# A change to a kernel

A Trainium2 kernel in Tile. Each change is traced through the code before it is run; then its result is given, and at the end why.

## The inputs

From the reference program:

~~~python
D_MODEL = 1024
BATCH = 1
SEQ = 512
DEPTH = 1
DEC_BATCH = 8
DEC_SEQ = 8
PAST_LEN = 1024
PAGE_SIZE = 128
N_META = 16
MIX_W = D_MODEL
S5_W = MIX_W // 2
S5_GROUP = 16
S5_GROUPS = S5_W // S5_GROUP
S5_STATE = 64
MLA_HEADS = 4
QK_NOPE = 128
QK_ROPE = 64
V_HEAD = 128
Q_RANK = 384
KV_RANK = 256
D_FF = 256 * ((8 * D_MODEL // 3 + 255) // 256)
CONV_W = 3
ROPE_BASE = 10000.0
Q_BLOCK = 128
EPS = 1e-6
IN_W = S5_W + Q_RANK + KV_RANK + QK_ROPE
ATTN_SCALE = 1.0 / math.sqrt(QK_NOPE + QK_ROPE)
N_PAGES = PAST_LEN // PAGE_SIZE
N_POOL = (DEC_BATCH * N_PAGES * 5) // 4
kernel_name = "hymba_s5_mla_convffn_step"
F32 = jnp.float32
~~~

The reference program's inputs, by name, type and shape:

~~~text
x_prompt: float32 [1, 512, 1024]
x_sample: float32 [8, 8, 1024]
cache_ckv: float32 [1, 80, 128, 256]
cache_kr: float32 [1, 80, 128, 64]
state_s5_re: float32 [1, 8, 32, 64]
state_s5_im: float32 [1, 8, 32, 64]
state_conv: float32 [1, 8, 2, 2816]
page_table: int32 [8, 8]
meta_tokens: float32 [16, 1024]
g_mix: float32 [1, 1024]
w_in: float32 [1, 1024, 1216]
g_q: float32 [1, 384]
w_uq: float32 [1, 384, 768]
g_kv: float32 [1, 256]
w_uk: float32 [1, 256, 4, 128]
w_uv: float32 [1, 256, 4, 128]
s5_a_re: float32 [1, 32, 64]
s5_a_im: float32 [1, 32, 64]
s5_log_dt: float32 [1, 32]
s5_b_re: float32 [1, 32, 64, 16]
s5_b_im: float32 [1, 32, 64, 16]
s5_c_re: float32 [1, 32, 16, 64]
s5_c_im: float32 [1, 32, 16, 64]
s5_d: float32 [1, 512]
w_glu: float32 [1, 512, 512]
w_out: float32 [1, 1024, 1024]
g_ffn: float32 [1, 1024]
w_gate: float32 [1, 1024, 2816]
w_up: float32 [1, 1024, 2816]
conv_w: float32 [1, 3, 2816]
conv_b: float32 [1, 2816]
w_down: float32 [1, 2816, 1024]
g_final: float32 [1024]
~~~

## The kernel

This version passes the check below. Parts that the changes do not touch are left out, as marked.

~~~python
import math
import re
from contextlib import ExitStack, nullcontext
import numpy as np
import concourse.bass as bass
import concourse.tile as tile
from concourse import mybir
F32 = mybir.dt.float32
F32R = mybir.dt.float32r
I32 = mybir.dt.int32
AF = mybir.ActivationFunctionType
ALU = mybir.AluOpType
PSUM = bass.MemoryType.PSUM
DRAM = bass.MemoryType.DRAM
ADD, SUB, MUL = ALU.add, ALU.subtract, ALU.mult
AX = mybir.AxisListType.X
D = 1024
NMETA = 16
NP = 528
NS = 64
NT = NP + NS
S5W = 512
G = 32
# ... lines 24 to 40 left out
TL = NMETA - 2
NL, NPL = NT - TL, NP - TL
NU, NPU = NT - NMETA, NP - NMETA
UH = ((0, 0, 296), (1, 296, NT))
HL = ((0, 0, 290), (1, 290, NL))
# ... lines 46 to 64 left out
def _consts():
# ... lines 66 to 68 left out
    r, c, rnd = np.arange(128)[:, None, None], np.arange(64)[None, None, :], np.arange(2)[None, :, None]
    smask = np.where((c // 8 == 4 * rnd + r // 32) & (c % 8 <= r % 8), 0.0, -1e30).astype(np.float32)
# ... lines 71 to 84 left out
def _layout(a):
    a = {n: np.asarray(v) for n, v in a.items()}
    c, rope = _consts()
    cat, tr = np.concatenate, np.transpose
    perm = np.arange(S5W).reshape(4, 8, H5).transpose(0, 2, 1).reshape(-1)
    def blocks(w, n=128):
        k = w.shape[0] // 128
        return w.reshape(k, 128, -1, n).transpose(2, 1, 0, 3)
    halves = lambda w: tr(w.reshape(16, 128))
    i16 = (np.arange(128)[:, None] % 16 == np.arange(16)[None, :]).astype(np.float32)
    rows = lambda w: w.reshape(-1, 128).T
    c["c_small"] = cat([rows(a["conv_w"]), rows(a["conv_b"]), rows(a["g_ffn"]), rows(a["s5_d"]), rows(a["g_q"]), rows(a["g_mix"]),
                        halves(a["s5_a_re"]), halves(a["s5_a_im"]), halves(np.repeat(a["s5_log_dt"].reshape(G, 1), P5, 1)), i16], 1)
    b = [a[n].reshape(16, 128, H5).transpose(1, 0, 2) for n in ("s5_b_re", "s5_b_im")]
    ct = [a[n].reshape(16, 2, H5, P5).transpose(1, 3, 0, 2).reshape(128, 16, H5) for n in ("s5_c_re", "s5_c_im")]
    c["c_s5"] = np.stack([np.stack(b, 1), np.stack(ct, 1)], 1)
    c["c_h0"] = np.stack([a[n].reshape(8, 16, 128).transpose(2, 0, 1) for n in ("state_s5_re", "state_s5_im")], 1).reshape(128, 256)
    c["c_p1"] = cat([np.broadcast_to(a["g_kv"].reshape(1, KVR), (128, KVR)), rope], 1)
    x = cat([a["meta_tokens"], a["x_prompt"][0], a["x_sample"].reshape(NS, D)], 0)
    c["xT"] = x.T.reshape(8, 128, NT).transpose(1, 0, 2)
    c["xrow"] = cat([x, np.zeros((640 - NT, D), np.float32)], 0).reshape(5, 128, D).transpose(1, 0, 2)
    c["b_in"] = blocks(a["w_in"][0][:, cat([perm, np.arange(S5W, S5W + QR)])])
    c["b_kv"] = blocks(a["w_in"][0][:, S5W + QR:], 320)[0]
    uq = a["w_uq"][0].reshape(QR, HEADS, DN + DR)
    rot = lambda h: uq[:, h:h + 2, DN:].reshape(QR, 2 * DR)
    c["b_uq"] = np.stack([blocks(w)[0] for w in (rot(0), uq[:, 0, :DN], uq[:, 1, :DN], rot(2), uq[:, 2, :DN], uq[:, 3, :DN])])
    c["b_uk"], c["b_uv"] = (blocks(a[n][0].reshape(KVR, 512), 512)[0] for n in ("w_uk", "w_uv"))
    c["b_ukT"] = a["w_uk"][0].transpose(2, 1, 0)
    c["b_glu"] = blocks(a["w_glu"][0][perm][:, perm])
    c["b_out"] = blocks(a["w_out"][0][cat([perm, np.arange(S5W, D)])])
    c["b_gate"], c["b_up"] = (blocks(a[n][0]) for n in ("w_gate", "w_up"))
    f = 0
    for i, n in enumerate(KN["chunks"]):
        c[f"b_down{i}"] = blocks(a["w_down"][0][128 * f:128 * (f + n)])
# ... lines 119 to 134 stand in the diff
BANKS = dict(A=4736, B=4736, C=2112, D=4096, E=6272, F=5152, G=7264, H=4096, J=2352)
class Banks:
    def __init__(self, pool):
        self.pool, self.used = pool, {}
        self.tile, self.dt = {}, {}
    def get(self, name, shape, dt, bank, at):
        n = int(np.prod(shape))
        size = -(-n // 8) * 8
        assert name not in self.used and at + size <= BANKS[bank], name
        live = {m: r for m, (b, *r) in self.used.items() if b == bank}
        if self.dt.get(bank) is not dt:
            assert not live, (name, live)
            self.tile[bank], self.dt[bank] = self.pool.tile([128, BANKS[bank]], dt, tag=bank, name=f"bank{bank}"), dt
        for m, (a, b) in live.items():
            assert b <= at or at + size <= a, (name, at, size, m, a, b)
        self.used[name] = (bank, at, at + size)
        t = self.tile[bank][:, at:at + n]
        if len(shape) > 1:
            ax = "abcdef"[:len(shape)]
            t = t.rearrange(f"p ({' '.join(ax)}) -> p {' '.join(ax)}", **{c: d for c, d in zip(ax[1:], shape[1:])})
        return t
    def free(self, n, bank, at):
        return all(b != bank or z <= at or at + n <= a for b, a, z in self.used.values())
    def rows(self, name, n, dt, *places):
        return Rows([(self.get(f"{name}_{i}", [m, n], dt, b, at), m) for i, (b, at, m) in enumerate(places)])
    def put(self, *names):
        for n in names:
            for m in [m for m in self.used if m == n or re.fullmatch(rf"{n}_\d", m)]:
                del self.used[m]
class Rows:
    def __init__(self, parts):
        self.at = [(t, i) for t, m in parts for i in range(m)]
# ... lines 167 to 175 left out
class Weights:
    def __init__(self, k, items):
        self.k, self.items = k, items
        self.raw, self.parts = {}, {}
        self.li = self.si = self.ti = 0
    def fill(self):
        ring = sum("at" not in self.items[i] for i in self.raw)
        while self.li < len(self.items) and (ring < 3 or "at" in self.items[self.li] or not self.items[self.li]["src"]):
# ... lines 184 to 188 left out
            if "at" in it:
                if not self.k.R.free(n, *it["at"]):
                    break
                raw = self.k.R.get(f"wraw{self.li}", [n], F32, *it["at"])
            else:
                raw = self.k.wpool.tile([128, 1024], F32, tag="raw", name="wraw")[:, :n]
                ring += 1
            if len(it["shape"]) == 2:
                raw = raw.rearrange("p (a b) -> p a b", a=it["shape"][0])
# ... lines 198 to 201 left out
    def split(self):
# ... lines 203 to 207 left out
        raw = it["raws"][0][1] if "raws" in it else None
# ... lines 209 to 212 left out
                h, l = (self.k.wtile(t, it["shape"]) for t in ("wh", "wl"))
# ... lines 214 to 217 left out
        for j, _ in it.pop("raws", ()):
# ... lines 219 to 223 left out
    def take(self, ahead=1):
        while self.si < min(len(self.items), self.ti + 1 + ahead):
            self.split()
        self.fill()
        self.ti += 1
        return self.parts.pop(self.ti - 1)
# ... lines 230 to 237 left out
def priority(name):
    def deco(f):
        def g(self, *args):
            with self.pri(name):
                return f(self, *args)
        return g
    return deco
class K:
    def __init__(self, tc, A, ctx):
        self.tc, self.nc, self.A = tc, tc.nc, A
        self.cpool = ctx.enter_context(tc.tile_pool(name="const", bufs=1))
        self.apool = ctx.enter_context(tc.tile_pool(name="arena", bufs=1))
        self.wpool = ctx.enter_context(tc.tile_pool(name="w", bufs=3))
        self.spool = ctx.enter_context(tc.tile_pool(name="small", bufs=2))
        self.s5p = ctx.enter_context(tc.tile_pool(name="s5p", bufs=1))
        self.psum = ctx.enter_context(tc.tile_pool(name="ps", bufs=1, space=PSUM))
        self.dram = ctx.enter_context(tc.tile_pool(name="dr", bufs=1, space=DRAM))
        self.R = Banks(self.apool)
# ... lines 256 to 260 left out
    def P(self, name, f):
        def g(*args):
            with self.pri(name):
                return f(*args)
        return g
    def after(self, a, b, sync=False):
        a, b = (getattr(i, "ins", i) for i in (a, b))
        c = mybir.DependencyClass
        self.tc.add_manual_dep(a, b.name, mybir.DependencyInfo(c.Sync if sync else c.NoSync, mybir.DependencyReason.DATA),
                               reason="order")
    def mm_ps(self):
        return Pair(lambda: self.psum.tile([128, 512], F32, tag="mm", bufs=KN["mmb"], name="mmp"))
    def tp_ps(self):
        return self.psum.tile([128, 512], F32, tag="tp", bufs=KN["tpb"], name="tpp")
    def bg_ps(self):
        return self.psum.tile([128, 512], F32, tag="bg" if KN["bgb"] else "tp", bufs=KN["bgb"] or KN["tpb"], name="bgp")
    def at(self, t):
        while self.now < t:
            yield 0.3
    def wtile(self, tag, shape, dt=F32R):
# ... lines 281 to 286 left out
    def tick(self):
        for f in list(self.flows):
            while f in self.flows and f[0] <= self.now:
                self.step(f)
# ... lines 291 to 307 left out
    def mm(self, out, lhsT, rhs, start, stop, **kw):
        self.nc.tensor.matmul(out, lhsT, rhs, start=start, stop=stop, **kw)
        n = int(np.prod(rhs.shape[1:]))
        self.now += max(n, 60) / 2400.0 * (1 if rhs.dtype == F32R else 4)
    def T(self, out, src):
        n = src.shape[0]
        self.nc.tensor.transpose(out, src, self.ident[:n, :n])
        self.now += 0.107
    def copy(self, dst, src, scale=1.0):
        self.nc.scalar.activation(dst, src, AF.Copy, scale=scale)
# ... lines 318 to 320 left out
        nc.vector.tensor_tensor(lo, src, hi, op=SUB)
# ... lines 322 to 340 left out
    def weights(self):
        A, R, nc, v = self.A, self.R, self.nc, self.nc.vector
        one = lambda src: (lambda raw: [(raw, src)])
# ... lines 344 to 347 left out
            def f(raw):
                self.split(raw, self.wc[:, 0, k0:k1], self.wc[:, 1, k0:k1])
            return f
        early = {3: ("C", 1024), 4: ("C", 0)}
# ... lines 352 to 378 left out
    def add_down(self, add, items, w, p, plan):
        src = lambda m: (lambda raw: [(raw, w[m])])
        vals, at = {}, {}
        def split(i, names, first):
            def f(_):
                W, V = self.W, vals.setdefault(i, {})
                if first:
                    r = [W.raw[m].rearrange("p (j s) c -> p s j c", s=2) for m in at[i][:2]]
                    V.update(A11=r[0][:, 0], A12=r[0][:, 1], A21=r[1][:, 0], A22=r[1][:, 1])
                    for n, c in enumerate(SUMS):
                        V[c] = self.dsum[-(i == 3)][:, n, :p]
                    for c, a, b, op in (("S1", "A21", "A22", ADD), ("S2", "S1", "A11", SUB), ("S4", "A12", "S2", SUB), ("S3", "A11", "A21", SUB)):
                        e = self.nc.gpsimd if KN["sume"][SUMS.index(c)] == "p" else self.nc.vector
                        e.tensor_tensor(V[c], V[a], V[b], op=op)
                h, l = (self.wtile(c, [2 * p, 128]) for c in ("wh", "wl"))
                out = {}
                for n, c in enumerate(names[:2]):
                    out[c] = h[:, p * n:p * n + p], l[:, p * n:p * n + p]
                if len(names) > 2:
                    a22 = self.a22[-(i == 3)]
                    out[names[2]] = a22[:, 0, :p], a22[:, 1, :p]
                for c in names:
                    self.split(V[c], *out[c])
                return out
            return f
        for i, names, _ in plan:
# ... lines 405 to 415 left out
    def startup(self):
        nc, A, R, v, cp, p = self.nc, self.A, self.R, self.nc.vector, self.cpool, self.nc.gpsimd
        S = nc.sync
# ... lines 419 to 422 left out
        self.W = W = self.weights()
        self.xh = R.get("xh", [8, NT], F32R, "A", 0)
        self.xl = R.get("xl", [8, NT], F32R, "B", 0)
        xr = R.get("x", [8, NT], F32, "G", 0)
# ... lines 427 to 455 left out
        self.st = cp.tile([128, 8, 5], F32, name="st")
        self.rx = cp.tile([128, 5], F32, name="rx")
        ps = self.bg_ps()
        for _ in range(KN["warm"]):
# ... lines 460 to 476 left out
        W.si = 2
# ... lines 478 to 484 left out
        st = self.st
# ... lines 486 to 499 left out
    def wfill(self, n):
        W, items = self.W, self.W.items
        W.items = items[:n]
        W.fill()
        W.items = items
# ... lines 505 to 517 left out
        nc, A, R, v, S = self.nc, self.A, self.R, self.nc.vector, self.nc.sync
        W = self.W
# ... lines 520 to 528 left out
        self.smask = self.cpool.tile([128, 2, 64], F32, name="smask")
        def evac(m):
            ps = self.ups.pop(m)
            for o, a, b in UH:
                v.tensor_tensor(us[:, m, ::-1, a // LC:b // LC].rearrange("p s c -> p c s"),
                                ps[:, o, :b - a].rearrange("p (c s) -> p c s", s=LC),
                                rxb[:, a:b].rearrange("p (c s) -> p c s", s=LC), op=MUL)
            S.dma_start(self.ud[m].rearrange("s p c -> p s c"), us[:, m])
            nc.gpsimd.dma_start(self.U[:, 8 * m:8 * m + 8].rearrange("p g c -> p (g c)"),
                        self.ud[m].rearrange("s (h g) c -> (s h) (g c)", g=8))
# ... lines 539 to 559 left out
        nc, R, v, W = self.nc, self.R, self.nc.vector, self.W
        cqh, cql = self.cqh, self.cql = R.get("cqh", [3, NL], F32R, "D", 0), R.get("cql", [3, NL], F32R, "D", 1776)
        acc, tmp = self.cpool.tile([128, NT], F32, name="zacc"), self.cpool.tile([128, 290], F32, name="ztmp")
        fq = self.cpool.tile([128, 4, 7], F32, name="fq")
        v.memset(fq[:, 0], 1.0)
        def evac(j, ps):
            g = self.gcol("q", j)
            for o, a, b in HL:
                p = ps[:, o, :b - a]
                self.copy(cqh[:, j, a:b], p, scale=g)
                v.scalar_tensor_tensor(cql[:, j, a:b], p, g, cqh[:, j, a:b], op0=MUL, op1=SUB)
                nc.scalar.activation(tmp[:, :b - a] if j else acc[:, TL + a:TL + b], p, AF.Square)
                if j:
                    nc.gpsimd.tensor_tensor(acc[:, TL + a:TL + b], acc[:, TL + a:TL + b], tmp[:, :b - a], op=ADD)
# ... lines 574 to 585 left out
        W.ti = 10
        self.zacc, self.ztmp = acc, tmp
# ... lines 588 to 599 left out
        ps = self.tp_ps()
# ... lines 601 to 612 left out
        self.fs, self.fn = fq[:, 2], fq[:, 3]
# ... lines 614 to 640 left out
        cs = [1.0 / math.factorial(j) for j in range(8)]
# ... lines 642 to 654 left out
    def s5_flow(self):
        nc, A, R, cp, sp, v, p = self.nc, self.A, self.R, self.cpool, self.s5p, self.nc.vector, self.nc.gpsimd
# ... lines 657 to 662 left out
        for _ in self.exp_acc(v, dt, ldt, NG, 0):
# ... lines 664 to 689 left out
        for _ in self.exp_acc(v, mag, m, NG, 1):
# ... lines 691 to 795 left out
        hc = self.ztmp[:, :256].rearrange("p (r b g) -> p r b g", r=2, b=8)
        self.copy(hc, hb[:, :, :, 75:83].rearrange("p g r b -> p r b g"))
        yield 0.7
        ps = self.bg_ps()
# ... lines 800 to 809 left out
    def w2_flow(self, eng, qs, at):
        R, pw, bb = self.R, self.pw, self.bb
        while not at and any(w in R.used for w in ("wraw3", "wraw4")):
            yield 0.2
        pt = R.get(f"w2pre{qs[0]}", [2, 2, 4, LC, H5], F32, "E" if at else "C", at)
        for q in qs:
            pre, tmp = pt[:, 0], pt[:, 1]
# ... lines 817 to 844 left out
        nc, A, R, v, p = self.nc, self.A, self.R, self.nc.vector, self.nc.gpsimd
# ... lines 846 to 849 left out
        self.cs = R.get("s5cs", [16, H5], F32, "J", 256)
# ... lines 851 to 900 left out
    def s5_out_flow(self):
        nc, R, S = self.nc, self.R, self.nc.sync
# ... lines 903 to 905 left out
        T = {}
# ... lines 907 to 943 left out
    def mla_phase(self):
        nc, A, R, v, sp, st, rope, S = (self.nc, self.A, self.R, self.nc.vector, self.spool, self.st, self.rope, self.nc.sync)
# ... lines 946 to 948 left out
        self.ckvS = cp.tile([128, 2, NS], F32, name="ckvS")
        self.krS = cp.tile([128, NS], F32, name="krS")
# ... lines 951 to 966 left out
        def inner2(i):
# ... lines 968 to 977 left out
            cs = rope[:n, i].rearrange("p (a j) -> p a j", a=2)
# ... lines 979 to 990 left out
        def inner_T(i):
# ... lines 992 to 1005 left out
            if i == 4:
                v.tensor_copy(self.ckvS, pb[:, :2, 16:80])
                v.tensor_copy(self.krS[:64], pb[:64, 2, 16:80])
        tokmm, inner, inner2, inner_T = (self.P(n, f) for n, f in (
            ("p_tokmm", tokmm), ("p_inner", inner), ("p_inner2", inner2), ("p_innerT", inner_T)))
        self.inner_T = inner_T
        S.dma_start(self.cmask, A["c_masks"][:, :128])
        S.dma_start(self.smask, A["c_masks"][:, 128:].rearrange("p (r c) -> p r c", r=2))
        for i in range(5):
# ... lines 1015 to 1018 left out
            if i == KN["zst"]:
                self.z_stats()
            if i in KN["wsp"]:
                self.W.split()
            self.tick()
        inner2(4)
        R.put("wc", "p1c")
    def sample_prep(self):
        nc, A, cp, v = self.nc, self.A, self.cpool, self.nc.vector
        pt = cp.tile([128, 8], I32, name="pt")
        blk = cp.tile([128, 1], I32, name="blk")
        self.idx = cp.tile([128, 8], I32, name="idx")
# ... lines 1031 to 1051 stand in the diff
        qr_ = [R.get(f"qr{p}", [3, NPL], F32R, "F", 2056 + 1544 * p) for p in range(2)]
        self.qh = lambda h: qn[h // 2][:, 0, h % 2]
        self.ql = lambda h: qn[h // 2][:, 1, h % 2]
        self.qa = lambda h: qr_[h // 2][:, h % 2]
        self.qrl = lambda p: qr_[p][:, 2]
        self.wukT = R.rows("wukT", 256, F32, ("E", 0, 2), ("H", 3392, 2))
# ... lines 1058 to 1063 stand in the diff
    @priority("p_qmm")
    def q_mm(self, w, ps, o):
        _, a, b = HL[o]
        t = slice(a, b)
        self.mm3(ps[:, o, :b - a], [(w[0][:, k], w[1][:, k], self.cqh[:, k, t], self.cql[:, k, t]) for k in range(3)])
    @priority("p_qrope")
    def q_rope(self, pair, ps):
        nc, v, rq = self.nc, self.nc.vector, self.rq
        qr = rq[:, 3]
        for o, c, d in HL:
            t, w = slice(c, d), d - c
            for g in range(4):
                d, s = rq[32 * g:32 * g + 32, 2, t], ps[32 * (g ^ 1):32 * (g ^ 1) + 32, o, :w]
                if KN["rog"][g] == "a":
                    self.copy(d, s)
# ... lines 1079 to 1081 left out
        nc.gpsimd.tensor_tensor(rq[:, 2], rq[:, 2], rq[:, 1], op=MUL)
        nc.gpsimd.tensor_tensor(qr, qr, rq[:, 2], op=ADD)
        for a in range(2):
            h = 2 * pair + a
            mine, other = slice(64 * a, 64 * a + 64), slice(64 - 64 * a, 128 - 64 * a)
            self.copy(self.qa(h)[mine], qr[mine, :NPL])
            self.copy(self.qa(h)[other], qr[mine, :NPL])
            v.tensor_tensor(self.qrl(pair)[mine], qr[mine, :NPL], self.qa(h)[mine], op=SUB)
            s = qr[mine, NPL:].rearrange("p (b t) -> p b t", b=8)
            self.copy(self.qrs[mine, :, h], s)
            v.tensor_copy(self.qrs[other, :, h], s)
        self.tick()
    @priority("p_qnope")
    def q_nope(self, h, ps):
        for o, a, b in HL:
            n = min(b, NPL) - a
            self.split(ps[:, o, :n], self.qh(h)[:, a:a + n], self.ql(h)[:, a:a + n])
        self.nc.vector.tensor_copy(self.qs[:, h], ps[:, 1, n:n + NS])
        self.tick()
    @priority("p_absorb")
    def absorb(self):
        v = self.nc.vector
        QL = self.QL = self.R.get("QL", [2, 8, 4, 8], F32, "H", 0)
        ps = self.tp_ps().rearrange("p (k h t) -> p k h t", k=2, h=4)
        for k in range(2):
            for h in range(4):
                self.mm(ps[:, k, h], self.wukT[:, h, 128 * k:128 * k + 128], self.qs[:, h], True, True)
        for k in range(2):
            v.tensor_copy(QL[:, k].rearrange("p b h t -> p h b t"), ps[:, k].rearrange("p h (b t) -> p h b t", b=8))
        self.R.put("wukT", "qs")
    def prompt_attn(self, hooks):
        nc, A, R, v, sp = self.nc, self.A, self.R, self.nc.vector, self.spool
        ukh, ukl = self.W.take()
        uvh, uvl = self.W.take(0)
        kk = R.get("kk", [2, 2, NP], F32R, "B", 0)
        vv = R.get("vv", [2, 5, 256], F32R, "B", 2112)
        pts = [R.get(n, [2012], F32R, "D", at) for n, at in (("pth", 0), ("ptl", 2016))]
# ... lines 1119 to 1134 left out
        S, st = {}, {}
# ... lines 1136 to 1143 left out
        def values(pair, i):
            ps = self.tp_ps().rearrange("p (i c) -> p i c", i=2)
            m = min(2, 5 - i)
            for j in range(m):
                t0 = 128 * (i + j)
                n = min(128, NP - t0)
                self.mm3(ps[:n, j], [(self.ckvh[:, k, t0:t0 + n], self.ckvl[:, k, t0:t0 + n],
                                      uvh[:, k, 256 * pair:256 * pair + 256], uvl[:, k, 256 * pair:256 * pair + 256])
                                     for k in range(2)])
            n = 128 if m == 2 else 16
            self.split(ps[:n, :m], vv[:n, 0, i:i + m], vv[:n, 1, i:i + m])
        def scores(h, i):
            u = units.index((h, i))
            q0, n = QT[i]
            kend = q0 + n
            kh, kl = kk[:, h % 2, 0], kk[:, h % 2, 1]
            rm = slice(64 * (h % 2), 64 * (h % 2) + 64)
            krh = (self.krs if h % 2 == 0 else self.kr2)[rm]
            one = kend <= 512
            ps = self.mm_ps()
            for o, a, b in (((0, 0, kend),) if one else ((0, 0, NA), (1, NA, kend))):
                out = ps[:n, o, :b - a]
                qs = slice(q0 - TL, q0 - TL + n)
                self.mm(out, self.qh(h)[:, qs], kh[:, a:b], True, False)
                self.mm(out, self.qh(h)[:, qs], kl[:, a:b], False, False)
                self.mm(out, self.ql(h)[:, qs], kh[:, a:b], False, False)
                self.mm(out, self.qa(h)[:, qs], self.krs[:, a:b], False, False)
                self.mm(out, self.qrl(h // 2)[rm, qs], krh[:, a:b], False, True)
            S[u] = (ps, one)
        def soft1(h, i):
# ... lines 1174 to 1181 left out
            P = pr[:n, u % 4]
# ... lines 1183 to 1188 left out
            for o, a, b in parts:
                nc.scalar.activation(P[:, a:b], ps[:n, o, :b - a], AF.Exp, scale=self.fs[:n, i:i + 1], bias=s[:n, 1:2],
                                     accum_out=s[:n, 6 + o:7 + o])
            if not one:
                v.tensor_tensor(s[:n, 6:7], s[:n, 6:7], s[:n, 7:8], op=ADD)
        def soft2(h, i):
            u = units.index((h, i))
            q0, n = QT[i]
            s, P = st[u], pr[:n, u % 4, :q0 + n]
            v.reciprocal(s[:n, 3:4], s[:n, 6:7])
            self.copy(P, P, scale=s[:n, 3:4])
        def transposes(h, i):
# ... lines 1201 to 1203 left out
            P = pr[:n, u % 4]
# ... lines 1205 to 1238 left out
        keys, values, scores, soft1, soft2, transposes, pv = (self.P(n, f) for n, f in (
# ... lines 1240 to 1247 left out
        done, due = [], []
        for s in range(len(units) + LAG):
            h, x = divmod(s, 5)
            if KN["s2d"] <= s < 20 + KN["s2d"]:
                soft2(*units[s - KN["s2d"]])
            if s >= LAG:
                g, i = units[s - LAG]
                transposes(g, i)
                done.append((g, i))
                for grp, members in ((0, (0, 1)), (1, (2, 3, 4))):
                    if i in members and all((g, m) in done for m in members):
                        due.append((s + KN["pvd"][grp], g, grp))
# ... lines 1260 to 1262 left out
            self.tick()
            if s < 20:
                scores(*units[s])
                self.tick()
                soft1(*units[s])
            if h == 2 and x == KN["valx"]:
                assert len([d for d in done if d[0] < 2]) == 10 and not any(d[1] < 2 for d in due)
                for j in (0, 2, 4):
                    values(1, j)
            if x == KN["keyx"] and h + 1 < HEADS:
                keys(h + 1)
            self.tick()
            if s in hooks:
# ... lines 1276 to 1427 stand in the diff
            for o, a, b in HL:
                self.mm3(ps[:, o, :b - a], [(wh[:, k], wl[:, k], gh[:, k, a:b], gl[:, k, a:b]) for k in range(4)])
            self.tick()
            sg = sgb[:, m % 2]
            for o, a, b in HL:
# ... lines 1433 to 1451 stand in the diff
        self.mm3(ps[:, o, :b - a], [(wh[:, k], wl[:, k], ys(k)[0][:, a:b], ys(k)[1][:, a:b]) for k in range(k0, k1)], k0 == 0, k1 == 8)
        self.tick()
    @priority("p_oadd")
    def out_add(self, m, o):
        ps = self.ow[m][1]
        _, a, b = HL[o]
        x = self.xr[:, m, a:b]
        self.nc.vector.tensor_tensor(x, ps[:, o, :b - a], x, op=ADD)
    def out_early(self, m):
        self.out_mm(m, 0)
        self.out_add(m, 0)
        del self.ow[m]
    @priority("p_oevac")
    def out_evac(self, m):
        nc, v = self.nc, self.nc.vector
        for o in (1,) if m in KN["pre"] else (0, 1):
            self.out_add(m, o)
        del self.ow[m]
        if m == 0:
            self.x2h, self.x2l = self.R.get("x2h", [8, NL], F32R, "F", 0), self.R.rows("x2l", NL, F32R, ("J", 0, 3), ("H", 0, 5))
            self.sq = self.R.get("sq", [3, NL], F32, "E", 0)
        x, sq, acc = self.xr[:, m], self.sq, self.sq[:, 2]
        g = self.gcol("ffn", m)
        self.copy(self.x2h[:, m], x, scale=g)
# ... lines 1476 to 1486 left out
        ps, a2 = self.tp_ps(), self.a2
# ... lines 1488 to 1505 left out
        nc, A, R, v = self.nc, self.A, self.R, self.nc.vector
# ... lines 1507 to 1511 left out
        nc, A, R, v = self.nc, self.A, self.R, self.nc.vector
# ... lines 1513 to 1567 left out
        bank, hand = {}, {}
# ... lines 1569 to 1577 left out
                        bank[i, b] = self.mm_ps()[:, 0, :HN] if last or b == "X" else self.tp_ps()[:, :HN]
# ... lines 1579 to 1637 left out
    def conv_out(self, go):
        nc, A, R = self.nc, self.A, self.R
        for c0, c1 in ((0, 12), (12, 22)):
# ... lines 1641 to 1647 left out
            cs = slice(128 * c0, 128 * c1)
# ... lines 1649 to 1651 left out
        nc, A, R = self.nc, self.A, self.R
# ... lines 1653 to 1673 left out
        ps = self.tp_ps()
# ... lines 1675 to 1681 left out
        ps = self.bg_ps()[:, 16 * half:16 * half + 9].rearrange("p (i k) -> p i k", k=3)
# ... lines 1683 to 1687 left out
        v.tensor_reduce(a, ps, axis=AX, op=ADD)
# ... lines 1689 to 1692 left out
        nc, A, x, fo = self.nc, self.A, self.xr, self.fo
# ... lines 1694 to 1706 left out
def body(tc, A):
    with ExitStack() as ctx:
        k = K(tc, A, ctx)
        R = k.R
# ... lines 1711 to 1717 left out
        W = k.W
        for n, (f, h) in enumerate(((k.q_rope, 0), (k.q_nope, 0), (k.q_nope, 1), (k.q_rope, 1), (k.q_nope, 2), (k.q_nope, 3))):
            w = W.take(1 if n else 0)
            ps = k.mm_ps()
# ... lines 1722 to 1727 left out
        R.put("cqh", "cql", "rq", "xh", "xl")
        k.ymh, k.yml = R.get("ymh", [HEADS, NL], F32R, "A", 0), R.get("yml", [HEADS, NL], F32R, "A", 2368)
        so = []
        def start_out():
            k.until(lambda: hasattr(k, 'taps_done'))
            so.append(k.start(k.s5_out_flow(), pri="f_out"))
        k.prompt_attn({KN["outs"]: start_out})
# ... lines 1735 to 1757 stand in the diff
        R.put("ysh", "ysl", "ymh", "yml")
        for f in list(k.flows):
            k.drain(f)
        k.ffn()
_OUTS = {"o_y_p": (1, 512, 1024), "o_y_s": (8, 8, 1024), "o_ckv_p": (1, 1, 528, 256), "o_kr_p": (1, 1, 528, 64),
         "o_re_p": (1, 1, 32, 64), "o_im_p": (1, 1, 32, 64), "o_conv_p": (1, 1, 2, 2816),
         "o_ckv_s": (1, 8, 8, 256), "o_kr_s": (1, 8, 8, 64), "o_re_s": (1, 8, 32, 64), "o_im_s": (1, 8, 32, 64),
         "o_conv_s": (1, 8, 2, 2816)}
def kernel(**inputs):
# ... lines 1767 to 1770 left out
    A = {}
    for n, a in arrays.items():
        A[n] = nc.dram_tensor(n, a.shape, mybir.dt.from_np(a.dtype), kind="ExternalInput").ap()
    for n, shape in _OUTS.items():
        A[n] = nc.dram_tensor(n, shape, F32, kind="ExternalOutput").ap()
# ... lines 1776 to 1779 left out
~~~

## The check

Each version is built for the chip and then run in the instruction-level simulator with its race detector on. The run must end, and the outputs must be finite and agree with the reference within bounds. A version can fail by a data race, a semaphore race, a deadlock, NaN or inf, wrong values, a read of memory that it has not written, or a refusal by the build. The simulator fills memory that was never written with NaN and refuses most reads of bytes that still belong to an earlier tile. Tile gives a tile its slot at its first write; tiles of one tag take their slots in the order in which the code first writes them, while other ready work may be reordered; a deadlock over slots is found when the kernel is built.

## Change 1, to the kernel above

~~~diff
--- before.py
+++ after.py
@@ -119,16 +119,21 @@
         f += n
     c["prevT"] = a["state_conv"][0].reshape(16, NF, 128).transpose(2, 1, 0)
     c["c_pt"] = np.repeat(a["page_table"], 16, axis=1).T
-    for n in ("cache_ckv", "cache_kr", "g_final"):
+    c["c_pg"] = a["page_table"].reshape(2, 4, 4, 2).transpose(0, 2, 1, 3).reshape(1, 64)
+    ck, kr = a["cache_ckv"][0], a["cache_kr"][0]
+    n = ck.shape[0]
+    c["cT"] = cat([ck.reshape(n, 128, 2, 128).transpose(0, 3, 2, 1).reshape(n, 128, 256),
+                   kr.reshape(n, 2, 64, 64).transpose(0, 1, 3, 2).reshape(n, 128, 64)], 2)
+    for n in ("cache_ckv", "g_final"):
         c[n] = a[n]
     return {n: np.ascontiguousarray(v) for n, v in c.items()}
 def dap(ap, off, dims):
     return bass.AP(tensor=ap.tensor, offset=ap.offset + off, ap=[list(d) for d in dims])
 KN = dict(bgb=1, chunks=(4, 6, 6, 6), cpo='0P1g2Wu34', cvo=0, endt=18.0, f_exp=24, f_s5=40, f_taps=28, gd=16,
-          gdep=(2, 3), gord=(0, 1, 2, 3, 4), keyx=0, kre='pvvvp', lag=4, ldo='0P1g2W34W', mmb=4,
+          gdep=(0, 1, 2), kslot=(0, 1, 0, 1, 0, 2, 0, 2), gord=(0, 1, 2, 3, 4), keyx=0, kre='pvvvp', lag=4, ldo='0P1g2W34W', mmb=4,
           order=(4, 3, 1, 2, 0), outs=2, outy=0.01, p_absorb=121, p_finT=-57, p_frows=126, p_inner2=243,
           p_innerT=-14, p_keys=26, p_pv=-261, p_qmm=25, p_qrope=-19, p_ropek=-199, p_scan=519, f_out=150, p_soft1=-22,
-          p_ssoft=21, p_vals=-14, p_w0=98, warm=14, p_w1=78, p_w3=146, pfill=(1, 1, 2, 2, 3, 3), pre=(2, 3), pvd=(1, 1),
+          p_ssoft=21, p_vals=-14, p_w0=98, warm=14, p_w1=78, p_w3=146, pfill=(1, 1, 2, 2, 3, 3), pre=(0, 1, 2, 3, 4, 5, 6, 7), pvd=(1, 1),
           rog='aaav', s2d=1, s5t=40.0, s5y=1.2, sume='pppp', swy=1.0, tapeng='vvvvvvvv',
           tapt=0, tapy=3.0, tpb=3, useng='vvpvppv', valx=4, w2q=((0, 2), (1, 3)), w2s=3.0, w2t=24.0, wsp=(2, 3),
           xdt=61.37, xdy=4.88, zst=4)
@@ -1031,21 +1036,30 @@
         nc.sync.dma_start(pt, A["c_pt"])
         nc.sync.dma_start(blk, A["c_blk"])
         v.scalar_tensor_tensor(self.idx, pt, 16.0, blk.to_broadcast([128, 8]), op0=MUL, op1=ADD)
-        self.raw = {}
+        self.raw, self.kts = {}, {}
+    KTS = ((("C", 0), ("C", 640), ("C", 1280), ("H", 3200)), (("J", 0), ("J", 640), ("J", 1280), ("G", 6144)),
+           (("E", 4096), ("E", 4736), ("F", 4096), ("G", 6144)))
+    @priority("p_kload")
+    def load_keys(self, s):
+        nc = self.nc
+        ld, pages = nc.values_load_multi_w_load_instructions(self.pg[0:1, 8 * s:8 * s + 8], engines=[mybir.EngineType.SP],
+                                                             min_val=0, max_val=79)
+        if s:
+            for i in ld:
+                self.after(i, self.kdma)
+        for j in range(4):
+            t = self.kts[s, j] = self.R.get(f"kt{s}_{j}", [2, 320], F32, *self.KTS[KN["kslot"][s]][j])
+            for i in range(2):
+                self.kdma = nc.sync.dma_start(t[:, i], self.A["cT"][bass.ds(pages[2 * j + i], 1)].rearrange("a p c -> p (a c)"))
     @priority("p_gather")
     def gather(self, b):
         nc, A = self.nc, self.A
-        ck = self.R.get(f"ck{b}", [2048], F32, "DDGGGEEE"[b], 2048 * (0, 1, 0, 1, 2, 0, 1, 2)[b])
-        kr = self.R.get(f"kr{b}", [512], F32, "CCCCHHGG"[b], (0, 512, 1024, 1536, 2816, 3328, 6144, 6656)[b])
-        off = bass.IndirectOffsetOnAxis(ap=self.idx[:, b:b + 1], axis=0)
-        g1 = nc.gpsimd.indirect_dma_start(out=kr, out_offset=None,
-                                          in_=A["cache_kr"][0].rearrange("n (r k) c -> (n r) (k c)", k=8), in_offset=off)
-        g2 = nc.gpsimd.indirect_dma_start(out=ck, out_offset=None,
-                                          in_=A["cache_ckv"][0].rearrange("n (r k) c -> (n r) (k c)", k=8), in_offset=off)
+        ck = self.R.get(f"ck{b}", [2048], F32, *(("G", 0), ("G", 2048), ("G", 4096), ("F", 0), ("F", 2048), ("E", 0), ("E", 2048), ("J", 0))[b])
+        g = nc.gpsimd.indirect_dma_start(out=ck, out_offset=None, in_=A["cache_ckv"][0].rearrange("n (r k) c -> (n r) (k c)", k=8),
+                                         in_offset=bass.IndirectOffsetOnAxis(ap=self.idx[:, b:b + 1], axis=0))
         if b in KN["gdep"]:
-            for g in (g1, g2):
-                self.after(g, self.ysd, True)
-        self.raw[b] = (ck, kr)
+            self.after(g, self.ysd, True)
+        self.raw[b] = ck
     def q_setup(self):
         R = self.R
         qn = [R.get(f"qn{p}", [2, 2, NPL], F32R, "FJ"[p], 0) for p in range(2)]
@@ -1058,6 +1072,8 @@
         for h in (0, 2):
             self.nc.sync.dma_start(self.wukT[:, h:h + 2], self.A["b_ukT"][:, h:h + 2])
         self.qs = R.get("qs", [4, 64], F32, "H", 768)
+        self.pg = R.get("pg", [64], F32, "H", 4032)[:1].bitcast(I32)
+        self.nc.sync.dma_start(self.pg, self.A["c_pg"])
         self.qrs = R.get("qrs", [8, 4, 8], F32, "H", 512)
         self.rq = R.get("rq", [4, NL], F32, "H", 1024)
         self.nc.sync.dma_start(self.rq[:, :2], self.A["c_ropeT"][:, :, TL:])
@@ -1276,152 +1292,164 @@
                 hooks[s]()
             if s == 12:
                 R.put("qn0", "qr0")
+            if s == 15:
+                R.put("ckv")
+                self.load_keys(0)
         for d in due:
             pv(*d[1:])
-        R.put("kk", "vv", "pth", "ptl", "ckv", "prob", "qn1", "qr1")
-    def sample_attn(self, fill):
-        nc, A, R, v, sp = self.nc, self.A, self.R, self.nc.vector, self.spool
+        R.put("kk", "vv", "pth", "ptl", "prob", "qn1", "qr1")
+    def sample_setup(self):
+        R = self.R
+        self.OLT = self.zacc[:, :512].rearrange("p (k h t) -> p k h t", k=2, h=4)
+        self.osb = self.ztmp[:, :256]
+        self.ckN = R.get("ckN", [256], F32, "H", 2816)[:64]
+        self.nc.sync.dma_start(self.ckN, self.A["o_ckv_s"][0].rearrange("b t r -> (b t) r"))
+        pn = R.get("pn", [192], F32, "H", 3840)
+        self.PnT, self.Pn = pn[:, :128], pn[:, 128:]
+        pq = R.get("P", [2, 1024], F32, "H", 768)
+        self.Ps, self.PT = pq[:, 0], pq[:, 1].rearrange("p (c t) -> p c t", c=8)
+        self.Sp, self.sst = {}, {}
+    @priority("p_sscores")
+    def s_scores(self, s):
         QL, qrs = self.QL, self.qrs
-        sm, pn2 = R.get("sm", [512 + 256 + 256], F32, "F", 4096), R.get("pn", [192], F32, "H", 3840)
-        OLT = sm[:, :512].rearrange("p (k h t) -> p k h t", k=2, h=4)
-        ckN, osb, PnT, Pn = sm[:64, 512:768], sm[:, 768:1024], pn2[:, :128], pn2[:, 128:]
-        nc.sync.dma_start(ckN, A["o_ckv_s"][0].rearrange("b t r -> (b t) r"))
-        ktb = R.get("kt", [2, 2, 2, 2, 256], F32, "F", 0)
-        krtb = R.get("krt", [4, 512], F32, "J", 0)
-        pq = R.get("P", [2, 1024], F32, "H", 768)
-        P, PT = pq[:, 0], pq[:, 1].rearrange("p (c t) -> p c t", c=8)
-        ev, X = [0], {}
-        def evac(dst, src):
-            ev[0] += 1
-            if ev[0] % 2:
-                self.copy(dst, src)
-            else:
-                v.tensor_copy(dst, src)
-        def rope_keys(rnd):
+        rnd, hc = divmod(s, 4)
+        if hc == 0:
+            self.Sp[rnd] = self.mm_ps()
+        for term in range(4):
             for j in range(4):
-                kr = self.raw[4 * rnd + j][1]
-                ps = self.tp_ps()
-                for i in range(4):
-                    self.T(ps[:, 128 * i:128 * i + 128], kr[:, 128 * i:128 * i + 128])
-                evac(krtb[:, j], ps)
-                R.put(f"kr{4 * rnd + j}")
-        def latT(rnd, hc):
-            i2, ih = hc // 2, hc % 2
+                b, kt = 4 * rnd + j, self.kts[s, j]
+                o = self.Sp[rnd][32 * j:32 * j + 32, hc // 2, 256 * (hc % 2):256 * (hc % 2) + 256]
+                if term < 2:
+                    self.mm(o, QL[:, term, b].rearrange("p h t -> p (h t)"), kt[:, :, 128 * term:128 * term + 128], term == 0, False)
+                else:
+                    a = term - 2
+                    r = slice(64 * a, 64 * a + 64)
+                    self.mm(o.rearrange("p (n k) -> p n k", n=2)[:, :, r], qrs[r, b].rearrange("p h t -> p (h t)"),
+                            kt[r, :, 256:320], False, True)
+        for j in range(4):
+            self.R.put(f"kt{s}_{j}")
+            del self.kts[s, j]
+        self.tick()
+    @priority("p_ssoft")
+    def s_soft(self, rnd):
+        nc, v, QL, qrs, P = self.nc, self.nc.vector, self.QL, self.qrs, self.Ps
+        Sp, Sn = self.Sp[rnd], self.bg_ps()
+        for j in range(4):
+            b = 4 * rnd + j
+            o = Sn[32 * j:32 * j + 32, :64]
+            for k in range(2):
+                self.mm(o, QL[:, k, b].rearrange("p h t -> p (h t)"), self.ckvS[:, k], k == 0, False)
+            self.mm(o, qrs[:64, b].rearrange("p h t -> p (h t)"), self.krS[:64], False, True)
+        st = self.sst[rnd] = self.spool.tile([128, 8], F32, name="sst")
+        for o in range(2):
+            v.tensor_reduce(st[:, 6 * o:6 * o + 1], Sp[:, o, :], axis=AX, op=ALU.max)
+        v.tensor_tensor(Sn[:, :64], Sn[:, :64], self.smask[:, rnd], op=ADD)
+        v.tensor_reduce(st[:, 1:2], Sn[:, :64], axis=AX, op=ALU.max)
+        v.tensor_tensor(st[:, 0:1], st[:, 0:1], st[:, 1:2], op=ALU.max)
+        v.tensor_tensor(st[:, 0:1], st[:, 0:1], st[:, 6:7], op=ALU.max)
+        fs, fn = (f[:, 5 + rnd:6 + rnd] for f in (self.fs, self.fn))
+        v.tensor_scalar(st[:, 2:3], st[:, 0:1], fn, None, op0=MUL)
+        for o in range(2):
+            nc.scalar.activation(P[:, 512 * o:512 * o + 512], Sp[:, o, :], AF.Exp, scale=fs, bias=st[:, 2:3],
+                                 accum_out=st[:, (3, 7)[o]:(4, 8)[o]])
+        nc.scalar.activation(self.Pn, Sn[:, :64], AF.Exp, scale=fs, bias=st[:, 2:3], accum_out=st[:, 4:5])
+    def s_values(self, rnd):
+        v, st, P, PT, osb = self.nc.vector, self.sst[rnd], self.Ps, self.PT, self.osb
+        v.tensor_tensor(st[:, 5:6], st[:, 3:4], st[:, 4:5], op=ADD)
+        v.tensor_tensor(st[:, 5:6], st[:, 5:6], st[:, 7:8], op=ADD)
+        v.reciprocal(st[:, 6:7], st[:, 5:6])
+        Pk = P.rearrange("p (n i) -> p i n", i=8)
+        for c4 in range(2):
+            ps = self.tp_ps().rearrange("p (c t) -> p c t", c=4)
+            for c in range(4):
+                self.T(ps[:, c], Pk[:, 4 * c4 + c])
+            (self.copy if c4 else v.tensor_copy)(PT[:, 4 * c4:4 * c4 + 4], ps)
+        pn = self.bg_ps()
+        self.T(pn[:64, :128], self.Pn)
+        v.tensor_copy(self.PnT[:64], pn[:64, :128])
+        yield
+        O = self.tp_ps()
+        for c in range(8):
             for j in range(4):
-                kt = ktb[:, hc % 2].rearrange("p x y k t -> p (x y) (k t)")[:, j]
-                ps = self.tp_ps()
-                for k in range(2):
-                    for i in range(2):
-                        c = 256 * (2 * (2 * ih + i) + i2) + 128 * k
-                        self.T(ps[:, 256 * k + 128 * i:256 * k + 128 * i + 128], self.raw[4 * rnd + j][0][:, c:c + 128])
-                evac(kt, ps)
-        def scores(rnd, hc):
-            i2, ih = hc // 2, hc % 2
-            cs = slice(256 * ih, 256 * ih + 256)
-            Sp = X["S"]
-            for term in range(3):
-                for j in range(4):
-                    b = 4 * rnd + j
-                    o = Sp[32 * j:32 * j + 32, i2, cs]
-                    if term < 2:
-                        kt = ktb[:, hc % 2].rearrange("p x y k t -> p (x y) k t")[:, j, term]
-                        self.mm(o, QL[:, term, b].rearrange("p h t -> p (h t)"), kt, term == 0, False)
-                    else:
-                        r = slice(64 * i2, 64 * i2 + 64)
-                        self.mm(o, qrs[r, b].rearrange("p h t -> p (h t)"), krtb[r, j, cs], False, True)
-        def soft(rnd):
-            Sp, Sn = X["S"], self.bg_ps()
-            for j in range(4):
-                b = 4 * rnd + j
-                o = Sn[32 * j:32 * j + 32, :64]
-                for k in range(2):
-                    self.mm(o, QL[:, k, b].rearrange("p h t -> p (h t)"), self.ckvS[:, k], k == 0, False)
-                self.mm(o, qrs[:64, b].rearrange("p h t -> p (h t)"), self.krS[:64], False, True)
-            st = X["st"] = sp.tile([128, 8], F32, name="sst")
-            for o in range(2):
-                v.tensor_reduce(st[:, 6 * o:6 * o + 1], Sp[:, o, :], axis=AX, op=ALU.max)
-            v.tensor_tensor(Sn[:, :64], Sn[:, :64], self.smask[:, rnd], op=ADD)
-            v.tensor_reduce(st[:, 1:2], Sn[:, :64], axis=AX, op=ALU.max)
-            v.tensor_tensor(st[:, 0:1], st[:, 0:1], st[:, 1:2], op=ALU.max)
-            v.tensor_tensor(st[:, 0:1], st[:, 0:1], st[:, 6:7], op=ALU.max)
-            fs, fn = (f[:, 5 + rnd:6 + rnd] for f in (self.fs, self.fn))
-            v.tensor_scalar(st[:, 2:3], st[:, 0:1], fn, None, op0=MUL)
-            for o in range(2):
-                nc.scalar.activation(P[:, 512 * o:512 * o + 512], Sp[:, o, :], AF.Exp, scale=fs, bias=st[:, 2:3],
-                                     accum_out=st[:, (3, 7)[o]:(4, 8)[o]])
-            nc.scalar.activation(Pn, Sn[:, :64], AF.Exp, scale=fs, bias=st[:, 2:3], accum_out=st[:, 4:5])
-        def values(rnd):
-            st = X["st"]
-            v.tensor_tensor(st[:, 5:6], st[:, 3:4], st[:, 4:5], op=ADD)
-            v.tensor_tensor(st[:, 5:6], st[:, 5:6], st[:, 7:8], op=ADD)
-            v.reciprocal(st[:, 6:7], st[:, 5:6])
-            for c4 in range(2):
-                ps = self.tp_ps().rearrange("p (c t) -> p c t", c=4)
-                for c in range(4):
-                    self.T(ps[:, c], P[:, 512 * c4 + 128 * c:512 * c4 + 128 * c + 128])
-                evac(PT[:, 4 * c4:4 * c4 + 4], ps)
-            pn = self.bg_ps()
-            self.T(pn[:64, :128], Pn)
-            v.tensor_copy(PnT[:64], pn[:64, :128])
-            yield
-            O = self.tp_ps()
-            for c in range(8):
-                i = 2 * (c % 4) + c // 4
-                for j in range(4):
-                    self.mm(O[32 * j:32 * j + 32, :256], PT[:, c, 32 * j:32 * j + 32],
-                            self.raw[4 * rnd + j][0][:, 256 * i:256 * i + 256], c == 0, False)
-            for j in range(4):
-                self.mm(O[32 * j:32 * j + 32, :256], PnT[:64, 32 * j:32 * j + 32], ckN, False, True)
-            v.tensor_scalar(osb, O[:, :256], st[:, 6:7], None, op0=MUL)
-            R.put(*[f"ck{4 * rnd + j}" for j in range(4)])
-            yield
-            ps = self.tp_ps()
-            for k in range(2):
-                self.T(ps[:, 128 * k:128 * k + 128], osb[:, 128 * k:128 * k + 128])
-                v.tensor_copy(OLT[:, k, :, 32 * rnd:32 * rnd + 32].rearrange("p h (b t) -> p h b t", b=4),
-                              ps[:, 128 * k:128 * k + 128].rearrange("p (b h t) -> p h b t", b=4, h=4))
-            yield
-        def score_round(rnd, done=()):
-            X["S"] = self.mm_ps()
-            steps = [lambda: rope_keys(rnd), lambda: latT(rnd, 0), lambda: latT(rnd, 1), lambda: scores(rnd, 0),
-                     lambda: latT(rnd, 2), lambda: scores(rnd, 1), lambda: latT(rnd, 3), lambda: scores(rnd, 2),
-                     lambda: scores(rnd, 3)]
-            done = dict(done)
-            for i, f in enumerate(steps):
-                f()
-                self.tick()
-                if i in done:
-                    done[i]()
-            soft(rnd)
-        rope_keys, latT, scores, soft = (self.P(n, f) for n, f in (
-            ("p_ropek", rope_keys), ("p_latT", latT), ("p_sscores", scores), ("p_ssoft", soft)))
-        score_round(0)
-        v0 = values(0)
-        nx = lambda: next(v0)
-        score_round(1, {1: nx, 2: nx, 3: nx})
-        for f in fill[0]:
-            f()
-        wuvr = R.get("wuvr", [2, 512], F32, "C", 0)
-        nc.sync.dma_start(wuvr, A["b_uv"])
-        v1 = values(1)
-        for f in fill[1:]:
-            for g in f:
-                g()
-            next(v1, None)
-        for _ in v1:
-            pass
+                self.mm(O[32 * j:32 * j + 32, :256], PT[:, c, 32 * j:32 * j + 32],
+                        self.raw[4 * rnd + j][:, 256 * c:256 * c + 256], c == 0, False)
+        for j in range(4):
+            self.mm(O[32 * j:32 * j + 32, :256], self.PnT[:64, 32 * j:32 * j + 32], self.ckN, False, True)
+        v.tensor_scalar(osb, O[:, :256], st[:, 6:7], None, op0=MUL)
+        self.R.put(*[f"ck{4 * rnd + j}" for j in range(4)])
+        yield
+        ps = self.tp_ps()
+        for k in range(2):
+            self.T(ps[:, 128 * k:128 * k + 128], osb[:, 128 * k:128 * k + 128])
+            v.tensor_copy(self.OLT[:, k, :, 32 * rnd:32 * rnd + 32].rearrange("p h (b t) -> p h b t", b=4),
+                          ps[:, 128 * k:128 * k + 128].rearrange("p (b h t) -> p h b t", b=4, h=4))
+        yield
+    def s_last(self):
         ps = self.tp_ps()[:, :256].rearrange("p (h t) -> p h t", h=4)
         for h in range(4):
             for k in range(2):
-                self.mm(ps[:, h], wuvr[:, k, 128 * h:128 * h + 128], OLT[:, k, h], k == 0, k == 1)
+                self.mm(ps[:, h], self.wuvr[:, k, 128 * h:128 * h + 128], self.OLT[:, k, h], k == 0, k == 1)
         self.split(ps, self.ymh[:, :, NPL:], self.yml[:, :, NPL:])
-        R.put("sm", "pn", "wuvr", "kt", "krt", "P", "QL", "qrs")
+        self.R.put("ckN", "pn", "wuvr", "P", "QL", "qrs", "pg")
+    def post_attn(self):
+        R, E = self.R, self.out_early
+        self.load_keys(1)
+        for b in range(3):
+            self.gather(b)
+        self.load_xr()
+        self.sample_setup()
+        g = self.glu()
+        next(g)
+        next(g)
+        self.s_scores(0)
+        self.load_keys(2)
+        self.s_scores(1)
+        self.load_keys(3)
+        next(g)
+        self.s_scores(2)
+        self.load_keys(4)
+        next(g, None)
+        for _ in g:
+            pass
+        self.gather(3)
+        self.gather(4)
+        self.s_scores(3)
+        self.gather(7)
+        self.load_keys(5)
+        self.gather(5)
+        self.gather(6)
+        self.s_soft(0)
+        E(0)
+        self.s_scores(4)
+        self.load_keys(6)
+        E(1)
+        v0, v1 = self.s_values(0), self.s_values(1)
+        next(v0)
+        self.s_scores(5)
+        self.load_keys(7)
+        E(2)
+        next(v0)
+        self.s_scores(6)
+        self.wuvr = R.get("wuvr", [2, 512], F32, "C", 0)
+        self.nc.sync.dma_start(self.wuvr, self.A["b_uv"])
+        E(3)
+        next(v0)
+        self.s_scores(7)
+        self.s_soft(1)
+        E(4)
+        E(5)
+        next(v1)
+        E(6)
+        next(v1)
+        E(7)
+        next(v1)
+        self.s_last()
     def glu(self):
         nc, R, v, yg = self.nc, self.R, self.nc.vector, self.yg
         gh, gl = R.get("ygh", [4, NL], F32R, "F", 0), R.get("ygl", [4, NL], F32R, "F", 2368)
         for m in range(4):
             self.split(yg[:, m, TL:], gh[:, m], gl[:, m])
-        sgb = R.get("sg", [2, NL], F32, "H", 1024)
+        sgb = R.get("sg", [2, NL], F32, "E", 0)
         for m in range(4):
             wh, wl = self.W.take(1 if m < 3 else 0)
             ps = self.mm_ps()
@@ -1433,19 +1461,16 @@
                 nc.scalar.activation(sg[:, a:b], ps[:, o, :b - a], AF.Sigmoid)
             v.tensor_tensor(sg, sg, yg[:, m, TL:], op=MUL)
             self.split(sg, self.ysh[:, m], self.ysl[:, m])
+            yield
         R.put("ygh", "ygl", "sg", "yg")
     def load_xr(self):
-        self.xr = self.R.rows("xr", NL, F32, ("D", 0, 7))
-        for a, b in ((0, 4), (4, 7)):
+        self.xr = self.R.rows("xr", NL, F32, ("D", 0, 7), ("E", 5536, 1))
+        for a, b in ((0, 4), (4, 7), (7, 8)):
             self.nc.sync.dma_start(self.xr[:, a:b], self.A["xT"][:, a:b, TL:])
-    def load_xr7(self):
-        x = self.R.get("xr7", [1, NL], F32, "E", 5536)
-        self.xr.at.append((x, 0))
-        self.nc.sync.dma_start(x, self.A["xT"][:, 7:8, TL:])
     @priority("p_omm")
     def out_mm(self, m, o, k0=0, k1=8):
         if m not in self.ow:
-            self.ow[m] = self.W.take(0 if m == 1 else 1), self.mm_ps()
+            self.ow[m] = self.W.take(1), self.mm_ps()
         (wh, wl), ps = self.ow[m]
         _, a, b = HL[o]
         ys = lambda k: (self.ysh[:, k], self.ysl[:, k]) if k < 4 else (self.ymh[:, k - 4], self.yml[:, k - 4])
@@ -1735,23 +1760,10 @@
         k.drain(k.s5)
         k.ysh, k.ysl = R.get("ysh", [4, NL], F32R, "B", 0), R.get("ysl", [4, NL], F32R, "B", 2368)
         k.drain(so[0])
-        for b in KN["gord"]:
-            k.gather(b)
-        k.glu()
-        for b in range(5, 8):
-            k.gather(b)
         k.ow = {}
-        early = [lambda m=m: k.out_early(m) for m in KN["pre"]]
-        both = [lambda m=m, o=o, e=e: k.out_mm(m, o, *e) for o, e in ((0, (0, 8)), (1, (0, 4))) for m in (0, 1)]
-        fill = [[k.load_xr], [], [], []]
-        for f, at in zip(early + both, KN["pfill"]):
-            fill[at].append(f)
-        k.sample_attn(fill)
-        k.load_xr7()
+        k.post_attn()
         for m in range(8):
-            if m > 1 and m not in KN["pre"]:
-                k.out_mm(m, 0)
-            k.out_mm(m, 1, 4 if m < 2 else 0)
+            k.out_mm(m, 1)
             k.out_evac(m)
             if m == 2:
                 k.start(k.ffn_setup(), pri="f_fs")
~~~

### Trace

1. The hunks in order.
- `_layout`: adds `c_pg` (1, 64), a reordered page table, and `cT` (80, 128, 320), transposed pages; drops `cache_kr`.
- `KN`: `gdep=(0,1,2)`, new `kslot`, `pre` = 0..7.
- `load_keys(s)`: SP register loads of 8 pages, four `kt` tiles [2, 320] in banks C, H, J, G, E, F, 8 DMAs. `gather` keeps only `ck`, in new places except for `ck5` and `ck6`.
- `q_setup`: `pg` at H 4032, an I32 view.
- `prompt_attn`: `ckv` freed at s == 15, then `load_keys(0)`.
- `sample_attn` becomes `sample_setup`, `s_scores`, `s_soft`, `s_values`, `s_last`, `post_attn`; `OLT` and `osb` move into `zacc` and `ztmp`.
- `glu` becomes a generator and `sg` moves to E 0. `xr` gains row 7 at E 5536. `out_mm` always calls `take(1)`.
- `body` calls `post_attn`.

2. Page order. `c_pg` has axes (rnd, j, hc, i) transposed to (rnd, hc, j, i), so the flat index is 8s + 2j + i with s = 4·rnd + hc. Then `pages[2*j+i]` is page 2hc + i of batch 4·rnd + j. For s=0, j=1 these are pages 0, 1 of batch 1; for s=7, j=3, pages 6, 7 of batch 7. The score column is 512·(hc//2) + 256·(hc%2) + 128i + token = 128·page + token, the natural position. N_POOL = 80 agrees with `max_val=79`.

3. Do values use the same order? `c_pt` repeats each page 16 times, so partition p gathers page p//16, row p%16 (assuming `c_blk`, which is left out), holding tokens 8(p%16) + k. Chunk c of `ck` at partition p is therefore position 8p + c. `Pk[:, i]` takes columns 8n + i, and its transpose puts position 8p + c at `PT[p, c]`. The two match.

4. `cT` content. Columns 128k + t hold `ck[t, 128k + p]`, so `kt[:, :, 128*term:...]` is [128, 2, 128], 256 moving columns against 256 output columns. The rope part has partition 64a + d and column = token 64a + t. `kt[r, :, 256:320]` meets output columns `r` of each page. `qrs` is written on both halves (`mine` and `other`), so `qrs[r, b]` is valid for a = 0 and 1.

5. Written-bits. Term 0 has start set and writes 256 columns of quadrant j. The start at hc=1 clears the bits of the bank for that quadrant, but the hc=0 group has ended, and the Trainium skill, page "PSUM — Partial Sum Buffer", states that only bits are cleared, not data. Terms 1 to 3 add where term 0 set the bits. By the written bits alone, the sums are right.

6. Is the PE ordering of the rope terms safe? The loop is `for term in range(4): for j in range(4)`. Term 2 has `r = slice(0, 64)`, a K=64 operand at row 0. Term 3 has `r = slice(64, 128)`, a K=64 operand at row 64. Both write `self.Sp[rnd][32*j:32*j+32, hc//2, ...]`.
- For s=0 the PE stream is: term 2, j=0..3 (row tile 0, quadrants 0..3 of half 0), then term 3, j=0..3 (row tile 64, quadrants 0..3 of the same half).
- Term 2 writes columns 0..63 and 128..191; term 3 writes 64..127 and 192..255. The columns are disjoint, but bank and quadrant are the same.
- The Trainium skill, page "PSUM — Partial Sum Buffer", states that two TensorE writes from different row tiles of one tiling mode into one bank × quadrant collide, and that software must synchronise them. A different address in the bank does not help.
- Tile gives two TensorE instructions queue order only, which does not cover different row tiles. Matmuls in distinct row groups run concurrently.
- No explicit drain stands between term 2 and term 3 in the printed code.
- The old code used `r = slice(64*i2, ...)` with output `Sp[..., i2, cs]`, so each row tile had its own bank. That separation is gone.

This bank conflict stands in every one of the eight `s_scores` calls.

7. Does the bank allocator refuse first? The extents in trace order:
- At s == 15, `kt0` takes C 0..1920 and H 3200..3840. `wukT` (H 3392) is put in `absorb`, and `pg` starts at 4032 and ends at 4096, the bank size. The home of `ckv` is in lines left out; its put just before points to C.
- `load_keys(1)`: J 0..1920 (`qn1` put; `s5cs` release not printed) and G 6144..6784. `ck0..2` take G 0..6144.
- `ckN` H 2816..3072, `pn` 3840..4032, `P` 768..2816 (`qs`, `rq` put): no overlap with `kt` at 3200.
- `load_keys(2)` and `(4)` reuse slot 0 after `s_scores(0)` and `(2)`; `load_keys(3)` reuses slot 1 after `s_scores(1)`.
- `ck3`, `ck4` take F 0..4096 after `ygh`, `ygl` are put; `ck7` takes J 0..2048 after `s_scores(3)`.
- `load_keys(5)`: E 4096..5376, below `xr` at 5536; F 4096..4736; G 6144 freed by `kt3_3`. `ck5`, `ck6` take E 0..4096 after `sg` is put.
- `load_keys(7)` follows `s_scores(5)`; `wuvr` at C 0 follows `s_scores(6)`.

No printed assertion fires. Weight items with an `at` place are left out.

8. PSUM slots, tag `mm`, 4 bufs. `Pair` is left out; read as two banks per pair. `Sp[0]` holds up to two banks from `s_scores(0)` to `s_soft(0)`, while `glu` m=2 and m=3 each take a pair and release it at the Sigmoid. `Sp[1]` lives from `s_scores(4)` to `s_soft(1)`. `out_early` writes half 0 only and `del self.ow[m]` drops it. At most four are live, and each release needs only earlier code, so no cycle shows.

9. `out_mm(m, 1)` in `body` finds `ow` empty for all m and calls `W.take(1)` again: 16 takes of `b_out`. The item list is in lines left out; if it is built from `KN["pre"]` it follows. Unsettled.

10. Reused buffers. `OLT` in `zacc` is written for rnd 0 and rnd 1 before `s_last` reads it; `osb` is written before its transpose. Both tiles are tracked, so earlier readers are ordered. `st` has 2 bufs, one per round. `s_soft(1)` overwrites `P` after the transposes of `v0`.

11. Register loads. `pg` is written by DMA in `q_setup` before the first load. `self.after(i, self.kdma)` passes the load as `a` and the previous DMA as `b`. By the printed signature the direction could read as load before earlier DMA, which only hoists the load; `pg` is ready, and either direction is acyclic. How the builder treats register pressure or a dynamic `bass.ds` source is not shown.

12. Weighing. Indexing, allocation and slots close on printed lines. Steps 9 and 11 leave unseen build risks with no printed fault. Step 6 is in the instruction stream on every schedule: row tiles 0 and 64 write one bank and quadrant back to back with nothing ordering them, first in `s_scores(0)`. The forecast is a failure by PSUM bank conflict, reported as a data race.

Verdict before the run: it fails with a data race (chance of passing: 27 in 100).

### Result

The version failed with a data race.

~~~text
PsumBankConflict: PSUM bank conflict (core 0): PE WRITE(mmp_2742) and the earlier PE WRITE(mmp_2742) both use PSUM bank 4, partitions 0-31, and nothing orders them: the earlier instruction is PE instruction #1248 and engine PE is only synchronized with PE instructions through #1215. PSUM collision: two Tensor Engine matmuls from different row tiles (stationary operands at SBUF partitions 0 and 64, tiling mode 64x32) write the same PSUM bank quadrant (partitions 0-31 and 0-31) without ordering. The PE array runs different row tiles of one tiling mode concurrently; on trn2 this is NRT error 1004 (PSUM_COLLISION) at 4 or more fp32 columns per matmul and silently wrong sums at 1-2 columns.
Prior Instruction I-2751 :  PE Matmult out=[dt.float32@mmp_2742_set:[[512, 32], [128, 2], [1, 64]]] in=[dt.float32@bankC_2383_set+256:[[2112, 64], [320, 2], [1, 64]], dt.float32@bankH_340_set+512:[[4096, 64], [1, 32]]] start_tensor_calc=False stop_tensor_calc=True tile_size=(64, 32) tile_position=(0, 0) 
Current Instruction I-2755 :  PE Matmult out=[dt.float32@mmp_2742_set+64:[[512, 32], [128, 2], [1, 64]]] in=[dt.float32@bankC_2383_set+135424:[[2112, 64], [320, 2], [1, 64]], dt.float32@bankH_340_set+262656:[[4096, 64], [1, 32]]] start_tensor_calc=False stop_tensor_calc=True tile_size=(64, 32) tile_position=(64, 0)  update:S[PE_49]+=13
~~~

## Trying a fix

Step 6 found it: I-2751 and I-2755 are terms 2 and 3 of `s_scores(0)` for j = 0, row tiles 0 and 64, both in bank 4, partitions 0-31. A repair gives each row tile its own bank; `c_pt` and `c_blk` must then gather values in that column order.

~~~diff
--- before.py
+++ after.py
@@ -119,5 +119,6 @@
         f += n
     c["prevT"] = a["state_conv"][0].reshape(16, NF, 128).transpose(2, 1, 0)
-    c["c_pt"] = np.repeat(a["page_table"], 16, axis=1).T
+    c["c_pt"] = np.tile(np.repeat(a["page_table"], 8, axis=1), (1, 2)).T
+    c["c_blk"] = (8 * (np.arange(128) // 64) + np.arange(128) % 8).astype(np.int32).reshape(128, 1)
     c["c_pg"] = a["page_table"].reshape(2, 4, 4, 2).transpose(0, 2, 1, 3).reshape(1, 64)
     ck, kr = a["cache_ckv"][0], a["cache_kr"][0]
@@ -1319,12 +1320,12 @@
             for j in range(4):
                 b, kt = 4 * rnd + j, self.kts[s, j]
-                o = self.Sp[rnd][32 * j:32 * j + 32, hc // 2, 256 * (hc % 2):256 * (hc % 2) + 256]
-                if term < 2:
-                    self.mm(o, QL[:, term, b].rearrange("p h t -> p (h t)"), kt[:, :, 128 * term:128 * term + 128], term == 0, False)
-                else:
-                    a = term - 2
-                    r = slice(64 * a, 64 * a + 64)
-                    self.mm(o.rearrange("p (n k) -> p n k", n=2)[:, :, r], qrs[r, b].rearrange("p h t -> p (h t)"),
-                            kt[r, :, 256:320], False, True)
+                for a in ((0, 1) if term < 2 else (term - 2,)):
+                    o = self.Sp[rnd][32 * j:32 * j + 32, a, 128 * hc:128 * hc + 128]
+                    if term < 2:
+                        c = 128 * term + 64 * a
+                        self.mm(o, QL[:, term, b].rearrange("p h t -> p (h t)"), kt[:, :, c:c + 64], term == 0, False)
+                    else:
+                        r = slice(64 * a, 64 * a + 64)
+                        self.mm(o, qrs[r, b].rearrange("p h t -> p (h t)"), kt[r, :, 256:320], False, True)
         for j in range(4):
             self.R.put(f"kt{s}_{j}")
~~~

In the rope terms, row tile 0 now writes only bank 0 of the pair and row tile 64 only bank 1. Score column 512a + 64·page + 8u + c meets `ck` partition 64a + 8·page + u, chunk c. New risks: both banks of `Sp` are held from hc 0, at most four `mm` banks with a `glu` pair, and `c_blk` is set without its old line in view. The unseen weight list for 16 takes remains. A pass is more likely than not. Chance of passing: 75 in 100.

The patched version passed the check.

The pass confirms the two-bank layout, the new gather order and the 16 takes, though the patched version was not run on a chip. It cures the fault: each row tile of the rope terms has its own bank, with no wait added. It costs 64 more term 0 and 1 matmuls, each half as wide, and likely both banks of `Sp` from the first call of a round. The shape of `c_blk` fitted. No other printed place needs mending.

## Why change 1 failed

The rule is in the message and in the Trainium skill, page "PSUM — Partial Sum Buffer": different row tiles of one tiling mode writing one bank × quadrant need software ordering, even at disjoint columns. The original kernel tied the row tile to the output half, `64 * i2` with `Sp[..., i2, cs]`.

A chip would be harmed: each rope matmul writes 128 columns, and that page reports error 1004 from 4 columns up (not run).

The trace in hindsight. Step 6 decided it, with the right cause. Two phrases in step 12 are false. "Indexing, allocation and slots close on printed lines" is false, because steps 3, 7 and 8 lean on lines left out. So is "write one bank and quadrant back to back". The pair sharing a quadrant is four matmuls apart; the adjacent pair, term 2 j=3 and term 3 j=0, writes quadrants 3 and 0.

Step 7 rested on unprinted places and releases, and step 8 on the unprinted `Pair`. The failing version was built, so no allocator assertion or slot deadlock arose. Step 9 (16 takes) rested on the unprinted item list, and "either direction is acyclic" in step 11 was a guess. The patched version keeps the lines of both steps and passed, so neither hid a fault.

Step 3 assumed the order in the left-out `c_blk`. The patched version writes its own `c_blk`, so no run shown bears that assumption out.

To carry over. When a change issues matmuls of one tiling mode whose operands start at different partitions (here 0 and 64), list the PSUM bank and quadrant that each one writes. A shared bank and quadrant needs ordering or a single row tile, even when the columns are disjoint; otherwise give each row tile its own bank.
